# A change to a kernel

A Trainium2 kernel in Tile for eight cores. Each change is traced through the code before it is run; then its result is given, and at the end why.

## The inputs

From the reference program:

~~~python
D_MODEL = 1024
BATCH = 1
SEQ = 1024
DEPTH = 2
GRID_W = 64
CTX_LEN = 256
N_MIXERS = 2
HEAD_DIM = 64
NORM_EPS = 1e-6
ATTN_SCALE = HEAD_DIM ** -0.5
A_HEADS = 16
A_KV_HEADS = 4
A_GROUP = A_HEADS // A_KV_HEADS
A_WIDTH = A_HEADS * HEAD_DIM
A_KV_WIDTH = A_KV_HEADS * HEAD_DIM
A_IN = 2 * A_WIDTH + 2 * A_KV_WIDTH
ROPE_THETA = 10000.0
ROPE_AXIS_DIM = HEAD_DIM // 2
ROPE_HALF = ROPE_AXIS_DIM // 2
Q_BLOCK = 128
B_HEADS = 16
B_WIDTH = B_HEADS * HEAD_DIM
B_IN = 4 * B_WIDTH
WIN_R = 8
WIN_C = 16
N_A_LAYERS = (DEPTH + N_MIXERS - 1) // N_MIXERS
N_B_LAYERS = DEPTH // N_MIXERS
kernel_name = "hybrid_gqa_natten_prefix_dit"
_drawn_inputs = setup_float32
def setup_float32(seed: int = 0) -> dict:
    key = jax.random.key(0)
    ks = jax.random.split(key, 20)
    f32 = jnp.float32
    d = D_MODEL
    nrm = lambda k, shp, s: (jax.random.normal(k, shp, f32) * s)
    return {
        "x": nrm(ks[0], (BATCH, SEQ, d), 1.0),
        "c": nrm(ks[1], (BATCH, d), 1.0),
        "ctx": nrm(ks[2], (BATCH, CTX_LEN, d), 1.0),
        "c_ctx": nrm(ks[3], (d,), 1.0),
        "norm_g": 1.0 + nrm(ks[4], (DEPTH, d), 0.02),
        "w_mod": nrm(ks[5], (DEPTH, d, 3 * d), 0.5 * d ** -0.5),
        "b_mod": nrm(ks[6], (DEPTH, 3 * d), 0.01),
        "a_w_in": nrm(ks[7], (N_A_LAYERS, d, A_IN), d ** -0.5),
        "a_q_norm_g": 1.0 + nrm(ks[8], (N_A_LAYERS, HEAD_DIM), 0.02),
        "a_k_norm_g": 1.0 + nrm(ks[9], (N_A_LAYERS, HEAD_DIM), 0.02),
        "a_w_out": nrm(ks[10], (N_A_LAYERS, A_WIDTH, d), A_WIDTH ** -0.5),
        "b_w_in": nrm(ks[11], (N_B_LAYERS, d, B_IN), d ** -0.5),
        "b_rpb": nrm(ks[12], (N_B_LAYERS, B_HEADS, 2 * WIN_R - 1, 2 * WIN_C - 1), 0.02),
        "b_w_out": nrm(ks[13], (N_B_LAYERS, B_WIDTH, d), B_WIDTH ** -0.5),
        "final_norm_g": 1.0 + nrm(ks[14], (d,), 0.02),
    }
def setup_float32(seed=0):
    import zlib
    import numpy as np
    out = dict(_drawn_inputs(seed))
    spreads = {}
    factors = {'ctx': 3.171,
     'norm_g': 8.0,
     'b_mod': 8.0,
     'a_q_norm_g': 8.0,
     'a_k_norm_g': 8.0,
     'b_rpb': 59.029,
     'final_norm_g': 8.337}
    for name, (base, spread) in spreads.items():
        noise = np.random.default_rng([zlib.crc32(name.encode()), seed]).standard_normal(out[name].shape)
        drawn = base * np.exp(spread * noise) if base else spread * noise
        out[name] = __import__('jax').numpy.asarray(drawn.astype(out[name].dtype))
    for name, factor in factors.items():
        out[name] = (out[name] * factor).astype(out[name].dtype)
    return out
def setup_inputs():
    return {k: jnp.asarray(v).astype(jnp.bfloat16) for k, v in setup_float32(0).items()}
~~~

## The kernel

This version passes the check below. Parts that the changes do not touch are left out, as marked.

~~~python
import numpy as np
import ml_dtypes
from concourse import bass, mybir
F32 = mybir.dt.float32
F32R = mybir.dt.float32r
F16 = mybir.dt.float16
BF = mybir.dt.bfloat16
ACT = mybir.ActivationFunctionType
ALU = mybir.AluOpType
AX = mybir.AxisListType
G8 = [list(range(8))]
NEG = -30000.0
CORES = ("core_a", "core_b", "hbm")
def input_shard_spec():
    return {
        "x": (None, CORES, None),
        "ctx": (None, CORES, None),
        "w_mod": (None, None, CORES),
        "b_mod": (None, CORES),
        "b_rpb": (None, CORES, None, None),
    }
def _tables():
    p = np.arange(128)
    d = p % 64
    axis, half, i = d // 32, (d % 32) // 16, d % 16
# ... lines 26 to 41 left out
    ms = np.where(ok, 0.0, NEG)
# ... lines 43 to 63 left out
LO = [0, 0, 0, 2, 4, 6, 8, 8]
NR = [8, 8, 9, 9, 9, 9, 8, 8]
UL = [(0, 4), (0, 4), (0, 5), (1, 6), (2, 7), (3, 8), (4, 8), (4, 8)]
def kernel(tc, ins, outs):
    nc = tc.nc
    out = outs[0]
    V, S, P, T = nc.vector, nc.scalar, nc.gpsimd, nc.tensor
# ... lines 71 to 76 left out
    with tc.sbuf_pool(name="w", bufs=1) as wp, tc.sbuf_pool(name="k", bufs=1) as kp, \
            tc.sbuf_pool(name="t", bufs=2) as tp, \
            tc.psum_pool(name="pa", bufs=2) as pa, tc.psum_pool(name="pb", bufs=4) as pb:
        def bank(shape, dt=F32, name="bk"):
            return pb.tile(shape, dt, name=name, tag="bk")
        def big(shape, dt=F32, name="bg"):
            return pa.tile(shape, dt, name=name, tag="bg")
        S.preload_act_table_set("natural_log_exp_and_others")
        dma = nc.sync.dma_start
        def after(d, ref):
            tc.add_manual_dep(d.ins, ref.ins.name, mybir.DependencyInfo(
                mybir.DependencyClass.Sync, mybir.DependencyReason.DATA), reason="queue order")
        xci = kp.tile([128, 2, 1024], BF, name="xci", tag="VC")
        xin, cin = xci[:, 0], xci[0:32, 1]
        vec = kp.tile([16, 128], BF, name="vec")
        vec2 = kp.tile([32, 128], BF, name="vec2")
        cb = kp.tile([128, 192], BF, name="cb")
        cf = kp.tile([128, 256], F32, name="cf")
        ch = kp.tile([128, 832], F16, name="ch")
        tab = kp.tile([128, 2, 160], F32, name="tab")
        wm = [wp.tile([128, 8, 384], BF, name="wm0", tag="wm")]
        wa = wp.tile([128, 8, 2560], BF, name="wa", tag="wa")
        wao = wp.tile([128, 8, 1024], BF, name="wao", tag="wao")
        gfb = wp.tile([128, 1024], BF, name="gfb")
        rp = kp.tile([30, 31], BF, name="rp")
# ... lines 102 to 105 left out
        dma(out=cb[:], in_=cb_d[:, :])
        dma(out=vec[0:8, :], in_=ins["c"][0].rearrange("(a b) -> a b", b=128))
        dma(out=vec[8:16, :], in_=ins["c_ctx"][:].rearrange("(a b) -> a b", b=128))
        dma(out=cin, in_=ins["ctx"][0])
        dma(out=xin, in_=ins["x"][0])
        dma(out=wm[0][:], in_=wmv[0])
        dma(out=vec2[0:16, :], in_=ins["norm_g"][:, :].rearrange("l (a b) -> (l a) b", b=128))
        dma(out=vec2[16:22, :], in_=ins["b_mod"][:, :].rearrange("l (a b) -> (l a) b", b=128))
        for u, nm in enumerate(("a_q_norm_g", "a_k_norm_g")):
            dma(out=vec2[22 + u:23 + u, :].rearrange("o (v d) -> o v d", v=2),
                in_=ins[nm][:, :].unsqueeze(1).broadcast_to([1, 2, 64]))
        dma(out=rp[:], in_=ins["b_rpb"][0].rearrange("h a b -> (h a) b"))
        dma(out=ch[:], in_=ch_d[:, :])
        dma(out=cf[:], in_=cf_d[:, :])
        dma(out=wa[:, :, 1024:1280], in_=wav[:, :, 1024:1280])
        idb, idf, idh = cb[:, 0:128], cf[:, 0:128], ch[:, 0:128]
        ones64 = ch[:, 128:192]
        onr = kp.tile([128, 128], F32R, name="onr")
        blr = kp.tile([128, 128], F32R, name="blr")
        one_f = kp.tile([128, 128], F32, name="one_f")
        V.memset(one_f[:], 1.0)
        V.tensor_copy(onr[:], one_f[:])
        V.tensor_copy(blr[:], cf[:, 128:256])
        epsc = kp.tile([128, 1], F32, name="epsc")
        V.memset(epsc[:], 1e-6)
        vps = bank([128, 16], BF, "vps")
        T.transpose(vps[:], vec[:], idb[0:16, 0:16])
        cT = kp.tile([128, 16], F32, name="cT")
        V.tensor_copy(cT[:], vps[:])
        sc = kp.tile([128, 4, 16], F32, name="sc")
        V.tensor_scalar_max(sc[:, 0], cT[:], -44.0)
        S.activation(sc[:, 1], sc[:, 0], ACT.Exp, scale=-1.0)
        S.activation(sc[:, 2], sc[:, 1], ACT.Ln, bias=1.0)
        S.activation(sc[:, 1], sc[:, 2], ACT.Exp, scale=-1.0)
        V.tensor_mul(sc[:, 3], sc[:, 1], cT[:])
        sl = kp.tile([128, 8, 4], F16, name="sl")
        slv = sc[:, 3].rearrange("p (v k) -> p k v", v=2)
        V.tensor_copy(sl[:, :, 0:2], slv)
        V.tensor_sub(sl[:, :, 2:4], slv, sl[:, :, 0:2])
        def matvec(l):
            ps = bank([128, 3, 4], name="mps")
            for s in range(3):
                for k in range(8):
                    T.matmul(ps[:, s, :], wm[l][:, k, 128 * s:128 * s + 128], sl[:, k, :],
                             start=(k == 0), stop=(k == 7))
            return ps
        def modloc(l, ps):
            loc = kp.tile([128, 3, 2], F32, name=f"mloc{l}")
            tmp = kp.tile([128, 3, 2], F32, name=f"mtmp{l}")
            V.tensor_copy(tmp[:], ps[:, :, 0:2])
            V.tensor_add(loc[:], tmp[:], ps[:, :, 2:4])
            V.tensor_add(loc[:], loc[:],
                         vt[:, 16 + 3 * l:19 + 3 * l].unsqueeze(2).broadcast_to([128, 3, 2]))
            al = kp.tile([128, 8, 3, 2], F32, name=f"mall{l}")
            return loc, al
        def modsend(cc, recv, loc, al):
            return cc.remote_dma_broadcast_einops(
                al[:].rearrange("p r s v -> p r (s v)"), loc[:].rearrange("p s v -> p (s v)"),
                remote_sem=recv, repeat="R p f -> S p R f")
        def modfin(l, al):
            m = al[:].rearrange("p r s v -> p (r s) v")
            a = kp.tile([128, 2, 8], F32, name=f"a{l}")
            sh = kp.tile([128, 2, 8], F32, name=f"sh{l}")
            gt = kp.tile([128, 2, 8], F32, name=f"gt{l}")
            gn = (g0T, g1T)[l]
            for v in range(2):
                V.scalar_tensor_tensor(a[:, v], m[:, 8:16, v], 1.0, gn, ALU.add, ALU.mult)
                V.tensor_copy(sh[:, v], m[:, 0:8, v])
                V.tensor_copy(gt[:, v], m[:, 16:24, v])
            return a, sh, gt
        xT = kp.tile([128, 8, 160], F32, name="xT", tag="xT")
        sq0 = tp.tile([128, 8, 160], F32R, name="sq0", tag="x5")
# ... lines 178 to 185 left out
        for k in (0, 4):
            V.tensor_copy(xT[:, k:k + 4, 0:128], xp[:, k:k + 4])
            S.activation(sq0[:, k:k + 4, 0:128], xp[:, k:k + 4], ACT.Square)
        def ssq_mm(ps, sq, k0, n):
            for k in range(k0, k0 + n):
                T.matmul(ps[:], onr[:], sq[:, k, :], start=(k == 0), stop=(k == 7))
        def rstd_from(ps, name):
            lnv = tp.tile([128, 160], F32, name="lnv", tag="lnv")
            rb = kp.tile([128, 160], F32, name=name)
            S.activation(lnv[:], ps[:], ACT.Ln, scale=1.0 / 1024, bias=epsc[:])
            S.activation(rb[:], lnv[:], ACT.Exp, scale=-0.5)
            return rb
        vps2 = bank([128, 32], BF, "vps2")
        T.transpose(vps2[:], vec2[:], idb[0:32, 0:32])
        vt = kp.tile([128, 32], F32, name="vt")
        V.tensor_copy(vt[:], vps2[:])
        g0T, g1T = vt[:, 0:8], vt[:, 8:16]
        mps0 = matvec(0)
        rps0 = bank([128, 160], name="rps")
        ssq_mm(rps0, sq0, 0, 8)
        loc0, al0 = modloc(0, mps0)
        with tc.collective(replica_groups=G8, shared_outs=[al0[:]], sems=1) as cc:
            (recv,) = cc.sems
            inc = modsend(cc, recv, loc0, al0)
            cc.wait_inc(recv, inc, acquire=[al0[:]])
        mtmp = kp.tile([128, 2], F32, name="mtmp")
# ... lines 212 to 214 left out
        h32 = tp.tile([128, 8, 160], F32, name="xn", tag="x5")
        for k in (0, 4):
            V.tensor_mul(h32[:, k:k + 4], xT[:, k:k + 4], rb0[:].unsqueeze(1).broadcast_to([128, 4, 160]))
        KAB = kp.tile([128, 9216], F16, name="KAB", tag="KAB")
        KA = KAB[:, 0:5120].rearrange("p (r g t) -> p r g t", r=8, g=4)
        KB = KAB[:, 5120:9216].rearrange("p (r g t) -> p r g t", r=8, g=4)
        KC = kp.tile([128, 4, 256], F16, name="KC", tag="KC")
        QB = kp.tile([128, 8, 2, 160], F16, name="QB", tag="QB")
        KBC = kp.tile([128, 4, 256], F16, name="KBC")
        for t_, v_ in ((QB, 0.0), (KBC, 1.0), (KB, 1.0)):
            P.memset(t_[64:128], v_)
        wm.append(wp.tile([128, 8, 384], BF, name="wm1", tag="wm"))
# ... lines 227 to 233 left out
        hhi = kp.tile([128, 8, 160], F16, name="hhi", tag="hhi")
        hlo = kp.tile([128, 8, 160], F16, name="hlo", tag="hlo")
# ... lines 236 to 245 left out
        SHUF = [(i + 16) % 32 for i in range(32)]
        gsc = kp.tile([128, 2, 2], F32, name="gsc")
# ... lines 248 to 250 left out
        gtab = kp.tile([128, 2, 2, 160], F32, name="gtab")
        for u in (1, 0):
            for w_ in range(2):
                P.tensor_scalar_mul(gtab[:, u, w_], tab[:, w_], gsc[:, w_, u:u + 1])
        def qk_proj(cols, n):
            ps = bank([128, n, 160], name="qps")
            for k in range(8):
                for m in range(n):
                    w_ = wa[:, k, cols + 128 * m:cols + 128 * m + 128]
                    T.matmul(ps[:, m, :], w_, hhi[:, k], start=(k == 0 and m == 0), stop=False,
                             skip_group_check=True)
                    T.matmul(ps[:, m, :], w_, hlo[:, k], start=False, stop=(k == 7), skip_group_check=True)
            return ps
        def qk_tail(ps, n, u):
            sq = tp.tile([128, n, 160], F32R, name="qsq", tag="qsq")
            S.activation(sq[:], ps[:], ACT.Square)
            ss = bank([128, n, 160], name="ssps")
            T.matmul(ss[:], blr[:], sq[:], start=True, stop=True)
            rs = tp.tile([128, n, 160], F32, name="rs", tag="rs")
            S.activation(rs[:], ss[:], ACT.Ln, scale=1.0 / 64, bias=epsc[:])
            S.activation(rs[:], rs[:], ACT.Exp, scale=-0.5)
            rot = tp.tile([128, n, 160], F32, name="rot", tag="rot")
            qg = tp.tile([128, n, 160], F32, name="qg", tag="qg")
            V.stream_shuffle(rot[:], ps[:], SHUF)
            cosb = gtab[:, u, 0].unsqueeze(1).broadcast_to([128, n, 160])
            sinb = gtab[:, u, 1].unsqueeze(1).broadcast_to([128, n, 160])
            P.tensor_mul(rot[:], rot[:], sinb)
            V.tensor_mul(qg[:], ps[:], cosb)
            V.tensor_add(qg[:], qg[:], rot[:])
            V.tensor_mul(qg[:], qg[:], rs[:])
            return qg
        ks = kp.tile([128, 2, 2, 160], F16, name="ks")
        khi = kp.tile([64, 2, 160], F16, name="khi")
        kg = qk_tail(qk_proj(1024, 2), 2, 1)
        V.tensor_copy(khi[:], kg[0:64])
        S.copy(ks[64:128, :, 1], kg[64:128])
        S.copy(ks[64:128, :, 0], kg[0:64])
        V.tensor_sub(ks[0:64, :, 0], kg[0:64], khi[:])
        V.tensor_sub(ks[0:64, :, 1], kg[64:128], ks[64:128, :, 1])
        vsb = kp.tile([128, 256], F16, name="vsb")
        vcs = kp.tile([32, 256], F16, name="vcs")
        vp = bank([128, 256], name="vp")
        for k in range(8):
            T.matmul(vp[:], hhi[:, k, 0:128], wa[:, k, 1280:1536], start=(k == 0), stop=(k == 7))
        S.copy(vsb[:], vp[:])
        vp2 = bank([32, 256], name="vp2")
        for k in range(8):
            T.matmul(vp2[:], hhi[:, k, 128:160], wa[:, k, 1280:1536], start=(k == 0), stop=(k == 7))
        S.copy(vcs[:], vp2[:])
        VA = kp.tile([128, 8, 256], F16, name="VA", tag="VA")
        VC = kp.tile([32, 8, 256], F16, name="VC", tag="VC")
        loc1, al1 = modloc(1, matvec(1))
        with tc.collective(replica_groups=G8, shared_outs=[KAB[:, 0:5120], VA[:], VC[:], al1[:]], sems=1) as cc:
            (recv,) = cc.sems
            inc = cc.remote_dma_broadcast_einops(
                KA.rearrange("p r g t -> p r (g t)"), ks[:].rearrange("p m a t -> p (m a t)"),
                remote_sem=recv, repeat="R p f -> S p R f")
            inc += cc.remote_dma_broadcast_einops(VA[:], vsb[:], remote_sem=recv, repeat="R p f -> S p R f")
            inc += cc.remote_dma_broadcast_einops(VC[:], vcs[:], remote_sem=recv, repeat="R p f -> S p R f")
            inc += modsend(cc, recv, loc1, al1)
            cc.wait_inc(recv, inc, acquire=[KAB[:, 0:5120], VA[:], VC[:], al1[:]])
        VC2 = kp.tile([128, 2, 256], F16, name="VC2")
        for a in range(4):
            nc.sync.dma_start(out=VC2[32 * a:32 * a + 32], in_=VC[:].rearrange("p (b a) c -> p a b c", a=4)[:, a])
        ctx_k = KA[:, :, :, 128:160].rearrange("p r g t -> p g r t")
        kref = P.tensor_copy(KC[:].rearrange("p g (r t) -> p g r t", r=8), ctx_k)
        for r in range(8):
            V.tensor_copy(KB[0:64, r], KA[64:128, r, :, 0:128])
        V.tensor_copy(KBC[0:64], KC[64:128])
        for d in (
                dma(out=wa[:, :, 1536:2048], in_=wav[:, :, 1536:2048]),
                dma(out=wa[:, :, 2048:2560], in_=wav[:, :, 2048:2560])):
            after(d, kref)
        QA = kp.tile([128, 8, 2, 160], F16, name="QA", tag="QA")
        def q_tail(ps, m0, n):
            qg = qk_tail(ps, n, 0)
            ms = slice(m0, m0 + n)
            S.copy(QA[64:128, ms, 1], qg[64:128])
            S.copy(QA[0:64, ms, 0], qg[0:64])
            V.tensor_sub(QB[0:64, ms, 1], qg[64:128], QA[64:128, ms, 1])
            V.tensor_sub(QB[0:64, ms, 0], qg[0:64], QA[0:64, ms, 0])
            S.copy(QA[64:128, ms, 0], qg[0:64])
            V.tensor_copy(QA[0:64, ms, 1], QA[64:128, ms, 1])
        prev = None
        for m0 in (0, 2, 4, 6):
            ps = qk_proj(128 * m0, 2)
            if prev is not None:
                q_tail(prev, m0 - 2, 2)
            prev = ps
        q_tail(prev, 6, 2)
        for d in (
                dma(out=wao[:], in_=ins["a_w_out"][0].rearrange("(k p) c -> p k c", p=128)),
                dma(out=gfb[:], in_=ins["final_norm_g"][:].rearrange("(o c) -> o c", o=1).broadcast_to([128, 1024]))):
            after(d, kref)
        wbA = wp.tile([128, 8, 2560], BF, name="wbA", tag="wa")
        wbB = wp.tile([128, 8, 512], BF, name="wbB", tag="wm")
        for a, c_ in enumerate((1024, 1536, 0, 512, 2048)):
            after(dma(out=wbA[:, :, 512 * a:512 * a + 512], in_=wbv[:, :, c_:c_ + 512]), kref)
        after(dma(out=wbB[:], in_=wbv[:, :, 2560:3072]), kref)
        def kx(t_, tc_, g, kc):
            if kc < 8:
                return t_[:, kc, g, 0:128]
            return tc_[:, g, 128 * (kc - 8):128 * (kc - 8) + 128]
        zo = kp.tile([128, 8, 160], F16, name="zo")
        m16 = kp.tile([128, 16], F16, name="m16")
        mc16 = kp.tile([128, 4], F16, name="mc16")
        def l0_max(g):
            mx = tp.tile([128, 4, 3], F32, name="mx", tag="mx")
            for jj in range(2):
                m = 2 * g + jj
                for q in range(3):
                    w_ = 512 if q < 2 else 256
                    pp = [bank([128, w_], name="smx") for _ in range(2)]
                    for par in range(2):
                        r_ = slice(64 * par, 64 * par + 64)
                        if q < 2:
                            rhs = (KB, KA)[par][r_, 4 * q:4 * q + 4, g, 0:128]
                        else:
                            rhs = (KBC, KC)[par][r_, g]
                        T.matmul(pp[par][:], QA[r_, m, par, 0:128], rhs, start=True, stop=True)
                    for par in range(2):
                        V.reduce_max(mx[:, 2 * jj + par, q:q + 1], pp[par][:], axis=AX.X)
            V.reduce_max(m16[:, 4 * g:4 * g + 4], mx[:], axis=AX.X)
            ps = bank([128, 256], name="smc")
            for j in range(4):
                T.matmul(ps[32 * j:32 * j + 32], QA[:, 2 * g + j // 2, j % 2, 128:160], KC[:, g],
                         start=True, stop=True)
            V.reduce_max(mc16[:, g:g + 1], ps[:], axis=AX.X)
            pr = bank([128, 512], name="mrow")
            for j in range(4):
                T.matmul(pr[64:65, 128 * j:128 * j + 128], m16[:, 4 * g + j:4 * g + j + 1], idh,
                         start=True, stop=True)
            S.activation(QB[64:65, 2 * g:2 * g + 2, :, 0:128],
                         pr[64:65, :].rearrange("o (a b t) -> o a b t", a=2, b=2), ACT.Copy, scale=-1.0)
            pr2 = bank([128, 128], name="mrow2")
            T.matmul(pr2[64:65, :], mc16[:, g:g + 1], idh, start=True, stop=True)
            S.activation(QB[64:65, 2 * g:2 * g + 2, :, 128:160],
                         pr2[64:65, :].rearrange("o (a b t) -> o a b t", a=2, b=2), ACT.Copy, scale=-1.0)
        def l0_att(g):
            qa = QA[:, 2 * g:2 * g + 2].rearrange("p a b t -> p (a b) t")
            qb = QB[:, 2 * g:2 * g + 2].rearrange("p a b t -> p (a b) t")
            ol = bank([128, 2, 2, 128], name="ol")
            for c2 in range(5):
                st = big([128, 2, 4, 128], name="st")
                for u in range(2):
                    kc = 2 * c2 + u
                    T.matmul(st[:, u], kx(KA, KC, g, kc), qa[:, :, 0:128], start=True, stop=False)
                    T.matmul(st[:, u], kx(KB, KBC, g, kc), qb[:, :, 0:128], start=False, stop=True)
                pt = tp.tile([128, 2, 2, 2, 128], F16, name="pt", tag="pt")
                S.activation(pt[:].rearrange("p u a b t -> p (u a b t)"), st[:].rearrange("p u a t -> p (u a t)"),
                             ACT.Exp)
                for u in range(2):
                    kc = 2 * c2 + u
                    if kc < 8:
                        vv = VA[:, kc, 64 * g:64 * g + 64]
                    else:
                        vv = VC2[:, kc - 8, 64 * g:64 * g + 64]
                    for par in range(2):
                        po = slice(64 * par, 64 * par + 64)
                        T.matmul(ol[po, 0], vv, pt[:, u, :, par, :], start=(kc == 0), stop=(kc == 9),
                                 skip_group_check=True)
                    for par in range(2):
                        po = slice(64 * par, 64 * par + 64)
                        T.matmul(ol[po, 1], ones64, pt[:, u, :, par, :], start=False, stop=(kc == 9),
                                 skip_group_check=True)
            rl = tp.tile([128, 2, 128], F32, name="rl", tag="rl")
            S.activation(rl[:], ol[:, 1], ACT.Ln)
            S.activation(rl[:], rl[:], ACT.Exp, scale=-1.0)
            V.tensor_mul(rl[:], rl[:], sz[:, 2 * g:2 * g + 2, 0:128])
            V.tensor_mul(zo[:, 2 * g:2 * g + 2, 0:128], ol[:, 0], rl[:])
            stc = bank([128, 2, 4, 32], name="stc")
            for u in range(2):
                T.matmul(stc[:, u], kx(KA, KC, g, 8 + u), qa[:, :, 128:160], start=True, stop=False)
                T.matmul(stc[:, u], kx(KB, KBC, g, 8 + u), qb[:, :, 128:160], start=False, stop=True)
            ptc = tp.tile([128, 2, 2, 2, 32], F16, name="ptc", tag="ptc")
            S.activation(ptc[:].rearrange("p u a b t -> p (u a b t)"), stc[:].rearrange("p u a t -> p (u a t)"),
                         ACT.Exp)
            olc = bank([128, 2, 2, 32], name="olc")
            for u in range(2):
                vv = VC2[:, u, 64 * g:64 * g + 64]
                for w_, lh in ((0, vv), (1, ones64)):
                    for par in range(2):
                        po = slice(64 * par, 64 * par + 64)
                        T.matmul(olc[po, w_], lh, ptc[:, u, :, par, :], start=(u == 0 and w_ == 0), stop=(u == 1),
                                 skip_group_check=True)
            rlc = tp.tile([128, 2, 32], F32, name="rlc", tag="rlc")
            S.activation(rlc[:], olc[:, 1], ACT.Ln)
            S.activation(rlc[:], rlc[:], ACT.Exp, scale=-1.0)
            V.tensor_mul(rlc[:], rlc[:], sz[:, 2 * g:2 * g + 2, 128:160])
            V.tensor_mul(zo[:, 2 * g:2 * g + 2, 128:160], olc[:, 0], rlc[:])
        def bias_tables():
            rpf = kp.tile([31, 2, 32], F16, name="rpf")
            rps = bank([31, 2, 32], name="rpps")
            for d in range(2):
                T.matmul(rps[:, d, :], rp[:], cb[0:30, 128 + 32 * d:160 + 32 * d], start=True, stop=True)
            V.tensor_copy(rpf[:], rps[:])
            raw = [kp.tile([128, 64, 30], F16, name=f"raw{d}", tag=f"raw{d}") for d in range(2)]
            for d in range(2):
                bnd = ch[0:31, 320 + 256 * d:576 + 256 * d].rearrange("p (a y) -> p a y", a=2)
                for q4 in range(4):
                    ps = bank([128, 16, 30], name="bps")
                    for c in range(16):
                        cc_ = q4 * 16 + c
                        for rho in range(2):
                            T.matmul(ps[64 * rho:64 * rho + 64, c, :], bnd[:, rho, 63 - cc_:127 - cc_],
                                     rpf[:, 1 - d, 0:30], start=True, stop=True)
                    S.copy(raw[d][:, 16 * q4:16 * q4 + 16], ps[:])
            BTe = kp.tile([128, 2, 14, 64], F16, name="BTe")
            BTi = kp.tile([128, 2, 10, 64], F16, name="BTi")
            BSe = kp.tile([128, 2, 14, 64], F16, name="BSe")
            BSi = kp.tile([128, 2, 832], F16, name="BSi")
            for d, Be in ((0, BTe), (1, BSe)):
                for h in range(2):
                    for rho in range(2):
                        pr = slice(64 * rho, 64 * rho + 64)
                        st = h * 15 + 1 - rho
                        P.tensor_add(Be[pr, h], raw[d][pr, :, st:st + 14].rearrange("p c f -> p f c"),
                                     ch[pr, 192 + 64 * d:256 + 64 * d].unsqueeze(1).broadcast_to([64, 14, 64]))
            P.tensor_copy(BTi[:], BTe[:, :, 2:12])
            P.memset(BTi[:, :, 0], NEG)
            P.memset(BTi[64:128, :, 1], NEG)
            P.memset(BTi[0:64, :, 9], NEG)
            P.memset(BSi[:, :, 576:832], 0.0)
            BSv = BSi[:, :, 0:576].rearrange("p h (e c) -> p h e c", c=64)
            P.tensor_copy(BSv, BSe[:, :, 2:11])
            P.memset(BSv[0:64, :, 8], NEG)
            P.memset(BSv[64:128, :, 0], NEG)
            return BTe, BTi, BSe, BSi
        l0_max(0)
        l0_max(1)
        sz = kp.tile([128, 8, 160], F16, name="sz", tag="sz")
        def silu_from(dst, ps, n):
            zc = kp.tile([128, n], F32, name="zc", tag="zc")
            ze = kp.tile([128, n], F32, name="ze", tag="ze")
            V.tensor_scalar_max(zc[:], ps, -44.0)
            S.activation(ze[:], zc[:], ACT.Exp, scale=-1.0)
            S.activation(ze[:], ze[:], ACT.Ln, bias=1.0)
            S.activation(ze[:], ze[:], ACT.Exp, scale=-1.0)
            V.tensor_mul(dst, ze[:], ps)
# ... lines 490 to 496 left out
        for g in range(4):
# ... lines 498 to 502 left out
            if g == 0:
                a1, sh1, gt1 = modfin(1, al1)
                shx = kp.tile([128, 8, 160], F16, name="shx", tag="hlo")
                P.tensor_copy(shx[:, :, 0:128], sh1[:, 0].unsqueeze(2).broadcast_to([128, 8, 128]))
                P.tensor_copy(shx[:, :, 128:160], sh1[:, 1].unsqueeze(2).broadcast_to([128, 8, 32]))
                gb = kp.tile([128, 1024], F16, name="gb", tag="VC")
                dg = kp.tile([128, 8, 128], F16, name="dg", tag="zc")
                on16 = kp.tile([128, 128], F16, name="on16")
# ... lines 511 to 517 left out
        wbo = kp.tile([128, 8, 1024], BF, name="wbo", tag="KAB")
        dma(out=wbo[:], in_=ins["b_w_out"][0].rearrange("(k p) c -> p k c", p=128))
        x1 = kp.tile([128, 8, 160], F32, name="x1")
        xa = tp.tile([128, 8, 160], F32, name="xa", tag="x5")
        sq1 = tp.tile([128, 8, 160], F32R, name="sq1", tag="x5")
        rps1 = bank([128, 160], name="rps1")
        for m0, n in ((0, 2), (2, 2), (4, 2), (6, 2)):
# ... lines 525 to 529 left out
            for m in range(n):
                for v, sl_ in ((0, slice(0, 128)), (1, slice(128, 160))):
                    V.scalar_tensor_tensor(x1[:, m0 + m, sl_], ps[:, m, sl_], gt0[:, v, m0 + m:m0 + m + 1],
                                           xT[:, m0 + m, sl_], ALU.mult, ALU.add)
                    S.activation(xa[:, m0 + m, sl_], x1[:, m0 + m, sl_], ACT.Copy,
                                 scale=a1[:, v, m0 + m:m0 + m + 1])
            S.activation(sq1[:, m0:m0 + n], x1[:, m0:m0 + n], ACT.Square)
            ssq_mm(rps1, sq1, m0, n)
        wbZ = wp.tile([128, 8, 1024], BF, name="wbZ", tag="wao")
        dma(out=wbZ[:], in_=wbv[:, :, 3072:4096])
        rb1 = rstd_from(rps1, "rb1")
        h1 = kp.tile([128, 8, 160], F16, name="h1")
        for k in range(0, 8, 2):
            V.tensor_mul(xa[:, k:k + 2], xa[:, k:k + 2], rb1[:].unsqueeze(1).broadcast_to([128, 2, 160]))
            V.tensor_add(h1[:, k:k + 2], xa[:, k:k + 2], shx[:, k:k + 2])
        KT = kp.tile([128, 2, 1280], F16, name="KT", tag="xT")
        QT = kp.tile([128, 2, 1024], F16, name="QT", tag="raw0")
        V1 = kp.tile([128, 10, 128], F16, name="V1", tag="hhi")
        for t_, v_ in ((KT, 1.0), (QT, 0.0)):
            V.memset(t_[64:128], v_)
        snd = kp.tile([128, 2, 8, 160], F16, name="snd", tag="QA")
        rcv = kp.tile([128, 2, 8, 160], F16, name="rcv", tag="QB")
        ks1, qs1, kr, qr = snd[:, 0], snd[:, 1], rcv[:, 0], rcv[:, 1]
        vs1 = kp.tile([128, 8, 160], F16, name="vs1", tag="sz")[:]
        vr = kp.tile([128, 8, 160], F16, name="vr", tag="hlo")[:]
        zs1 = kp.tile([128, 8, 128], F16, name="zs1", tag="KC")[:]
        sz1 = kp.tile([128, 8, 128], F16, name="sz1", tag="VA")[:]
        def proj(w_of, n_tok, emit):
            for m0, n in ((0, 3), (3, 3), (6, 2)):
                ps = bank([128, n, n_tok], name="p1")
                for m in range(n):
                    for k in range(8):
                        T.matmul(ps[:, m], w_of(m0 + m, k), h1[:, k, 0:n_tok], start=(k == 0), stop=(k == 7))
                emit(m0, n, ps)
        def a2a(dst, src):
            with tc.collective(replica_groups=G8, shared_outs=[dst], sems=1) as cc:
                (recv,) = cc.sems
                inc = cc.remote_dma_broadcast_einops(dst, src, remote_sem=recv, rearrange="R p S f -> S p R f")
                cc.wait_inc(recv, inc, acquire=[dst])
        def wA(base):
            return lambda m, k: wbA[:, k, base + 128 * m:base + 128 * m + 128]
        proj(wA(0), 160, lambda m0, n, ps: S.copy(ks1[:, m0:m0 + n], ps[:]))
# ... lines 572 to 581 left out
        for h in range(2):
            r_ = slice(64 * h, 64 * h + 64)
            V.tensor_copy(QT[0:64, h].rearrange("p (r t) -> p r t", r=8), qr[r_, :, 0:128])
        proj(lambda m, k: wbZ[:, k, 128 * m:128 * m + 128], 128,
             lambda m0, n, ps: silu_from(zs1[:, m0:m0 + n].rearrange("p a b -> p (a b)"),
                                         ps[:].rearrange("p a b -> p (a b)"), n * 128))
        a2a(sz1, zs1)
        late = wp.tile([128, 16384], F16, name="late", tag="wa")
        wo2 = late[:, 0:8192].rearrange("p (k c) -> p k c", k=8)
        RA = late[:, 8192:16384].bitcast(BF).rearrange("p (r c) -> p r c", r=8)
        ogt = kp.tile([128, 2, 8, 128], F16, name="ogt", tag="raw1")
        og, oT = ogt[:, 0], ogt[:, 1]
        m1 = kp.tile([128, 8, 2], F16, name="m1")
        junk = kp.tile([128, 512], F16, name="junk")
        def l1_max(t):
            inter = 2 <= t <= 5
            w2 = 320 if inter else 256
            c0 = LO[t] // 2
            p1 = [bank([128, 512], name="s1") for _ in range(2)]
            p2 = [bank([128, w2], name="s2") for _ in range(2)]
            for h in range(2):
                r_ = slice(64 * h, 64 * h + 64)
                T.matmul(p1[h][:], qr[r_, t, 0:128], kr[r_, c0:c0 + 4, 0:128], start=True, stop=True)
            for h in range(2):
                r_ = slice(64 * h, 64 * h + 64)
                T.matmul(p2[h][:, w2 - 256:w2], qr[r_, t, 0:128], kr[r_, :, 128:160], start=True, stop=True)
                if inter:
                    T.matmul(p2[h][:, 0:64], qr[r_, t, 0:128], kr[r_, c0 + 4, 0:64], start=True, stop=True)
            for h in range(2):
                mx = tp.tile([128, 2], F32, name="mx1", tag="mx1")
                if inter:
                    b1 = BSi[:, h, 0:512]
                else:
                    e0 = LO[t] - 2 * t + 7 - 1
                    b1 = BSe[:, h, e0:e0 + 8].rearrange("p e c -> p (e c)")
                V.tensor_tensor_reduce(junk[:], p1[h][:], b1, 1.0, -3e38, ALU.add, ALU.max, mx[:, 0:1])
                if inter:
                    V.tensor_tensor_reduce(junk[:, 0:320], p2[h][:], BSi[:, h, 512:832], 1.0, -3e38,
                                           ALU.add, ALU.max, mx[:, 1:2])
                else:
                    V.reduce_max(mx[:, 1:2], p2[h][:], axis=AX.X)
                V.reduce_max(m1[:, t, h:h + 1], mx[:], axis=AX.X)
            pr = bank([128, 256], name="mr1")
            for h in range(2):
                T.matmul(pr[64:65, 128 * h:128 * h + 128], m1[:, t, h:h + 1], idh, start=True, stop=True)
            S.activation(QT[64:65, :, 128 * t:128 * t + 128], pr[64:65, :].rearrange("o (h t) -> o h t", h=2),
                         ACT.Copy, scale=-1.0)
        def l1_att(t):
# ... lines 630 to 634 left out
            for h in range(2):
                st = big([128, nb, 128], name="st1")
                q = QT[:, h, 128 * t:128 * t + 128]
                for i in range(nb):
                    kcol = 128 * (u0 + i) if i < nu else 1024 + 128 * (i - nu)
                    T.matmul(st[:, i], KT[:, h, kcol:kcol + 128], q, start=True, stop=(i >= nu))
                    if i < nu:
                        f0 = 2 * t - 2 * (u0 + i)
                        b_ = BTi[:, h, f0 + 4:f0 + 6] if inter else BTe[:, h, f0 + 6:f0 + 8]
                        T.matmul(st[:, i], idh, b_.rearrange("p f c -> p (f c)"), start=False, stop=True)
                pt = tp.tile([128, 7, 128], F16, name=f"pt1{h}", tag=("pt", "pt1")[h])
                S.activation(pt[:, 0:nb], st[:], ACT.Exp)
                pts.append(pt)
            ol = bank([128, 2, 128], name="ol1")
            for i in range(nb):
                vi = u0 + i if i < nu else 8 + i - nu
                for w_ in range(2):
                    for h in range(2):
                        po = slice(64 * h, 64 * h + 64)
                        lh = (V1[:, vi, po], ones64)[w_]
                        T.matmul(ol[po, w_], lh, pts[h][:, i], start=(i == 0 and w_ == 0), stop=(i == nb - 1),
                                 skip_group_check=True)
            rl = tp.tile([128, 128], F32, name="rl1", tag="rl1")
            S.activation(rl[:], ol[:, 1], ACT.Ln)
            S.activation(rl[:], rl[:], ACT.Exp, scale=-1.0)
            V.tensor_mul(rl[:], rl[:], sz1[:, t])
            V.tensor_mul(og[:, t], ol[:, 0], rl[:])
        l1_max(0)
        l1_max(1)
        vt1 = bank([128, 8, 128], F16, name="vt1")
        vt2 = bank([128, 2, 128], F16, name="vt2")
        for r in range(8):
            T.transpose(vt1[:, r], vr[:, r, 0:128], idh)
        for r in range(8):
            T.transpose(vt2[32 * (r % 4):32 * (r % 4) + 32, r // 4], vr[:, r, 128:160], idh)
        V.tensor_copy(V1[:, 0:8], vt1[:])
        V.tensor_copy(V1[:, 8:10], vt2[:])
        for t in range(8):
            if t < 6:
                l1_max(t + 2)
            l1_att(t)
            (V if t % 4 else P).tensor_mul(wo2[:, t], wbo[:, t], gb[:])
        a2a(oT, og)
        fin = big([128, 2, 512], name="fin")
        for a in range(2):
            for k in range(4):
                T.matmul(fin[:, a, 128 * k:128 * k + 128], x1[:, 4 * a + k, 0:128], idf, start=(k == 0), stop=False,
                         skip_group_check=True)
        for a in range(2):
            for k in range(8):
                T.matmul(fin[:, a], oT[:, k], wo2[:, k, 512 * a:512 * a + 512], start=False, stop=(k == 7),
                         skip_group_check=True)
        ssq = kp.tile([128, 4], F32, name="ssq")
        V.memset(ssq[:], 0.0)
        sqj = kp.tile([128, 512], F16, name="sqj")
        for a in range(2):
            S.activation(sqj[:], fin[:, a], ACT.Square, accum_out=ssq[:, a:a + 1])
        V.tensor_add(ssq[:, 2:3], ssq[:, 0:1], ssq[:, 1:2])
        S.activation(ssq[:, 3:4], ssq[:, 2:3], ACT.Ln, scale=1.0 / 1024, bias=epsc[:])
        S.activation(ssq[:, 3:4], ssq[:, 3:4], ACT.Exp, scale=-0.5)
        res = kp.tile([128, 1024], BF, name="res")
        for a in range(2):
            V.scalar_tensor_tensor(res[:, 512 * a:512 * a + 512], fin[:, a], ssq[:, 3:4],
        gfb[:, 512 * a:512 * a + 512], ALU.mult, ALU.mult)
        with tc.collective(replica_groups=G8, shared_outs=[RA], sems=1) as cc:
            (recv,) = cc.sems
            inc = cc.remote_dma_broadcast_einops(RA, res[:], remote_sem=recv, repeat="R p f -> S p R f")
            cc.wait_inc(recv, inc, acquire=[RA])
        for a in range(2):
            nc.sync.dma_start(out=out[0].rearrange("(r p) c -> p r c", p=128)[:, 4 * a:4 * a + 4],
                              in_=RA[:, 4 * a:4 * a + 4])
~~~

## The check

Each version is built for the chip and then run in the instruction-level simulator with its race detector on. The run must end, and the outputs must be finite and agree with the reference within bounds. A version can fail by a data race, a semaphore race, a deadlock, NaN or inf, wrong values, a read of memory that it has not written, or a refusal by the build. The simulator fills memory that was never written with NaN and refuses most reads of bytes that still belong to an earlier tile. Tile gives a tile its slot at its first write; tiles of one tag take their slots in the order in which the code first writes them, while other ready work may be reordered; a deadlock over slots is found when the kernel is built.

## Change 1, to the kernel above

~~~diff
--- before.py
+++ after.py
@@ -203,6 +203,9 @@
         mps0 = matvec(0)
         rps0 = bank([128, 160], name="rps")
         ssq_mm(rps0, sq0, 0, 8)
+        warm = bank([128, 512], name="warm")
+        for k in range(9):
+            T.matmul(warm[:], idb, xin[:, 0:512], start=True, stop=True)
         loc0, al0 = modloc(0, mps0)
         with tc.collective(replica_groups=G8, shared_outs=[al0[:]], sems=1) as cc:
             (recv,) = cc.sems
@@ -279,14 +282,7 @@
             V.tensor_add(qg[:], qg[:], rot[:])
             V.tensor_mul(qg[:], qg[:], rs[:])
             return qg
-        ks = kp.tile([128, 2, 2, 160], F16, name="ks")
-        khi = kp.tile([64, 2, 160], F16, name="khi")
-        kg = qk_tail(qk_proj(1024, 2), 2, 1)
-        V.tensor_copy(khi[:], kg[0:64])
-        S.copy(ks[64:128, :, 1], kg[64:128])
-        S.copy(ks[64:128, :, 0], kg[0:64])
-        V.tensor_sub(ks[0:64, :, 0], kg[0:64], khi[:])
-        V.tensor_sub(ks[0:64, :, 1], kg[64:128], ks[64:128, :, 1])
+        kps = qk_proj(1024, 2)
         vsb = kp.tile([128, 256], F16, name="vsb")
         vcs = kp.tile([32, 256], F16, name="vcs")
         vp = bank([128, 256], name="vp")
@@ -297,6 +293,14 @@
         for k in range(8):
             T.matmul(vp2[:], hhi[:, k, 128:160], wa[:, k, 1280:1536], start=(k == 0), stop=(k == 7))
         S.copy(vcs[:], vp2[:])
+        ks = kp.tile([128, 2, 2, 160], F16, name="ks")
+        khi = kp.tile([64, 2, 160], F16, name="khi")
+        kg = qk_tail(kps, 2, 1)
+        V.tensor_copy(khi[:], kg[0:64])
+        S.copy(ks[64:128, :, 1], kg[64:128])
+        S.copy(ks[64:128, :, 0], kg[0:64])
+        V.tensor_sub(ks[0:64, :, 0], kg[0:64], khi[:])
+        ks_ref = V.tensor_sub(ks[0:64, :, 1], kg[64:128], ks[64:128, :, 1])
         VA = kp.tile([128, 8, 256], F16, name="VA", tag="VA")
         VC = kp.tile([32, 8, 256], F16, name="VC", tag="VC")
         loc1, al1 = modloc(1, matvec(1))
@@ -309,18 +313,30 @@
             inc += cc.remote_dma_broadcast_einops(VC[:], vcs[:], remote_sem=recv, repeat="R p f -> S p R f")
             inc += modsend(cc, recv, loc1, al1)
             cc.wait_inc(recv, inc, acquire=[KAB[:, 0:5120], VA[:], VC[:], al1[:]])
+        VXa = [tp.tile([128, 4, 576], F16, name="VX", tag="x5") for _ in range(2)]
+        VX2 = kp.tile([128, 2, 576], F16, name="VX2", tag="VX2")
+        def ones_of(t_):
+            return t_[:, :, 0:512].rearrange("p c (g x) -> p c g x", x=128)[:, :, :, 0:64]
+        def v_of(t_):
+            return t_[:, :, 64:576].rearrange("p c (g x) -> p c g x", x=128)[:, :, :, 0:64]
         VC2 = kp.tile([128, 2, 256], F16, name="VC2")
-        for a in range(4):
-            nc.sync.dma_start(out=VC2[32 * a:32 * a + 32], in_=VC[:].rearrange("p (b a) c -> p a b c", a=4)[:, a])
-        ctx_k = KA[:, :, :, 128:160].rearrange("p r g t -> p g r t")
-        kref = P.tensor_copy(KC[:].rearrange("p g (r t) -> p g r t", r=8), ctx_k)
-        for r in range(8):
-            V.tensor_copy(KB[0:64, r], KA[64:128, r, :, 0:128])
-        V.tensor_copy(KBC[0:64], KC[64:128])
+        for t_ in (VXa[0], VXa[1], VX2):
+            P.memset(ones_of(t_), 1.0)
+            P.memset(t_[:, :, 512:576], 1.0)
         for d in (
                 dma(out=wa[:, :, 1536:2048], in_=wav[:, :, 1536:2048]),
                 dma(out=wa[:, :, 2048:2560], in_=wav[:, :, 2048:2560])):
-            after(d, kref)
+            after(d, ks_ref)
+        for a in range(4):
+            dma(out=VC2[32 * a:32 * a + 32], in_=VC[:].rearrange("p (b a) c -> p a b c", a=4)[:, a])
+        ctx_k = KA[:, :, :, 128:160].rearrange("p r g t -> p g r t")
+        kref = P.tensor_copy(KC[:].rearrange("p g (r t) -> p g r t", r=8), ctx_k)
+        for i in range(2):
+            V.tensor_copy(v_of(VXa[i]), VA[:, 4 * i:4 * i + 4].rearrange("p c (g d) -> p c g d", g=4))
+        P.tensor_copy(v_of(VX2), VC2[:].rearrange("p c (g d) -> p c g d", g=4))
+        P.tensor_copy(KBC[0:64], KC[64:128])
+        for r in range(8):
+            P.tensor_copy(KB[0:64, r], KA[64:128, r, :, 0:128])
         QA = kp.tile([128, 8, 2, 160], F16, name="QA", tag="QA")
         def q_tail(ps, m0, n):
             qg = qk_tail(ps, n, 0)
@@ -328,7 +344,7 @@
             S.copy(QA[64:128, ms, 1], qg[64:128])
             S.copy(QA[0:64, ms, 0], qg[0:64])
             V.tensor_sub(QB[0:64, ms, 1], qg[64:128], QA[64:128, ms, 1])
-            V.tensor_sub(QB[0:64, ms, 0], qg[0:64], QA[0:64, ms, 0])
+            P.tensor_sub(QB[0:64, ms, 0], qg[0:64], QA[0:64, ms, 0])
             S.copy(QA[64:128, ms, 0], qg[0:64])
             V.tensor_copy(QA[0:64, ms, 1], QA[64:128, ms, 1])
         prev = None
@@ -356,20 +372,13 @@
         mc16 = kp.tile([128, 4], F16, name="mc16")
         def l0_max(g):
             mx = tp.tile([128, 4, 3], F32, name="mx", tag="mx")
-            for jj in range(2):
-                m = 2 * g + jj
+            for j in range(4):
+                lh = QA[:, 2 * g + j // 2, j % 2, 0:128]
                 for q in range(3):
-                    w_ = 512 if q < 2 else 256
-                    pp = [bank([128, w_], name="smx") for _ in range(2)]
-                    for par in range(2):
-                        r_ = slice(64 * par, 64 * par + 64)
-                        if q < 2:
-                            rhs = (KB, KA)[par][r_, 4 * q:4 * q + 4, g, 0:128]
-                        else:
-                            rhs = (KBC, KC)[par][r_, g]
-                        T.matmul(pp[par][:], QA[r_, m, par, 0:128], rhs, start=True, stop=True)
-                    for par in range(2):
-                        V.reduce_max(mx[:, 2 * jj + par, q:q + 1], pp[par][:], axis=AX.X)
+                    ps = bank([128, 512 if q < 2 else 256], name="smx")
+                    rhs = KA[:, 4 * q:4 * q + 4, g, 0:128] if q < 2 else KC[:, g]
+                    T.matmul(ps[:], lh, rhs, start=True, stop=True)
+                    V.reduce_max(mx[:, j, q:q + 1], ps[:], axis=AX.X)
             V.reduce_max(m16[:, 4 * g:4 * g + 4], mx[:], axis=AX.X)
             ps = bank([128, 256], name="smc")
             for j in range(4):
@@ -390,6 +399,17 @@
             qa = QA[:, 2 * g:2 * g + 2].rearrange("p a b t -> p (a b) t")
             qb = QB[:, 2 * g:2 * g + 2].rearrange("p a b t -> p (a b) t")
             ol = bank([128, 2, 2, 128], name="ol")
+            def vx(kc, par):
+                t_ = VXa[kc // 4][:, kc % 4] if kc < 8 else VX2[:, kc - 8]
+                return t_[:, 128 * g + 64 * (1 - par):128 * g + 64 * (1 - par) + 128]
+            def gated(o_, n_, sl_):
+                rl = tp.tile([128, 2, n_], F32, name="rl", tag=f"rl{n_}")
+                S.activation(rl[0:64], o_[64:128, 0], ACT.Ln)
+                S.activation(rl[64:128], o_[0:64, 1], ACT.Ln)
+                S.activation(rl[:], rl[:], ACT.Exp, scale=-1.0)
+                V.tensor_mul(rl[:], rl[:], sz[:, 2 * g:2 * g + 2, sl_])
+                V.tensor_mul(zo[0:64, 2 * g:2 * g + 2, sl_], o_[0:64, 0], rl[0:64])
+                V.tensor_mul(zo[64:128, 2 * g:2 * g + 2, sl_], o_[64:128, 1], rl[64:128])
             for c2 in range(5):
                 st = big([128, 2, 4, 128], name="st")
                 for u in range(2):
@@ -401,23 +421,10 @@
                              ACT.Exp)
                 for u in range(2):
                     kc = 2 * c2 + u
-                    if kc < 8:
-                        vv = VA[:, kc, 64 * g:64 * g + 64]
-                    else:
-                        vv = VC2[:, kc - 8, 64 * g:64 * g + 64]
                     for par in range(2):
-                        po = slice(64 * par, 64 * par + 64)
-                        T.matmul(ol[po, 0], vv, pt[:, u, :, par, :], start=(kc == 0), stop=(kc == 9),
-                                 skip_group_check=True)
-                    for par in range(2):
-                        po = slice(64 * par, 64 * par + 64)
-                        T.matmul(ol[po, 1], ones64, pt[:, u, :, par, :], start=False, stop=(kc == 9),
-                                 skip_group_check=True)
-            rl = tp.tile([128, 2, 128], F32, name="rl", tag="rl")
-            S.activation(rl[:], ol[:, 1], ACT.Ln)
-            S.activation(rl[:], rl[:], ACT.Exp, scale=-1.0)
-            V.tensor_mul(rl[:], rl[:], sz[:, 2 * g:2 * g + 2, 0:128])
-            V.tensor_mul(zo[:, 2 * g:2 * g + 2, 0:128], ol[:, 0], rl[:])
+                        T.matmul(ol[:, par], vx(kc, par), pt[:, u, :, par, :], start=(kc == 0 and par == 0),
+                                 stop=(kc == 9), skip_group_check=True)
+            gated(ol, 128, slice(0, 128))
             stc = bank([128, 2, 4, 32], name="stc")
             for u in range(2):
                 T.matmul(stc[:, u], kx(KA, KC, g, 8 + u), qa[:, :, 128:160], start=True, stop=False)
@@ -427,17 +434,10 @@
                          ACT.Exp)
             olc = bank([128, 2, 2, 32], name="olc")
             for u in range(2):
-                vv = VC2[:, u, 64 * g:64 * g + 64]
-                for w_, lh in ((0, vv), (1, ones64)):
-                    for par in range(2):
-                        po = slice(64 * par, 64 * par + 64)
-                        T.matmul(olc[po, w_], lh, ptc[:, u, :, par, :], start=(u == 0 and w_ == 0), stop=(u == 1),
-                                 skip_group_check=True)
-            rlc = tp.tile([128, 2, 32], F32, name="rlc", tag="rlc")
-            S.activation(rlc[:], olc[:, 1], ACT.Ln)
-            S.activation(rlc[:], rlc[:], ACT.Exp, scale=-1.0)
-            V.tensor_mul(rlc[:], rlc[:], sz[:, 2 * g:2 * g + 2, 128:160])
-            V.tensor_mul(zo[:, 2 * g:2 * g + 2, 128:160], olc[:, 0], rlc[:])
+                for par in range(2):
+                    T.matmul(olc[:, par], vx(8 + u, par), ptc[:, u, :, par, :], start=(u == 0 and par == 0),
+                             stop=(u == 1), skip_group_check=True)
+            gated(olc, 32, slice(128, 160))
         def bias_tables():
             rpf = kp.tile([31, 2, 32], F16, name="rpf")
             rps = bank([31, 2, 32], name="rpps")
@@ -544,7 +544,7 @@
             V.tensor_add(h1[:, k:k + 2], xa[:, k:k + 2], shx[:, k:k + 2])
         KT = kp.tile([128, 2, 1280], F16, name="KT", tag="xT")
         QT = kp.tile([128, 2, 1024], F16, name="QT", tag="raw0")
-        V1 = kp.tile([128, 10, 128], F16, name="V1", tag="hhi")
+        V1 = kp.tile([128, 10, 192], F16, name="V1", tag="VX2")
         for t_, v_ in ((KT, 1.0), (QT, 0.0)):
             V.memset(t_[64:128], v_)
         snd = kp.tile([128, 2, 8, 160], F16, name="snd", tag="QA")
@@ -648,17 +648,17 @@
             ol = bank([128, 2, 128], name="ol1")
             for i in range(nb):
                 vi = u0 + i if i < nu else 8 + i - nu
-                for w_ in range(2):
-                    for h in range(2):
-                        po = slice(64 * h, 64 * h + 64)
-                        lh = (V1[:, vi, po], ones64)[w_]
-                        T.matmul(ol[po, w_], lh, pts[h][:, i], start=(i == 0 and w_ == 0), stop=(i == nb - 1),
-                                 skip_group_check=True)
+                for h in range(2):
+                    T.matmul(ol[:, h], V1[:, vi, 64 * h:64 * h + 128], pts[h][:, i], start=(i == 0 and h == 0),
+                             stop=(i == nb - 1), skip_group_check=True)
             rl = tp.tile([128, 128], F32, name="rl1", tag="rl1")
-            S.activation(rl[:], ol[:, 1], ACT.Ln)
+            S.activation(rl[0:64], ol[64:128, 0], ACT.Ln)
+            S.activation(rl[64:128], ol[0:64, 1], ACT.Ln)
             S.activation(rl[:], rl[:], ACT.Exp, scale=-1.0)
             V.tensor_mul(rl[:], rl[:], sz1[:, t])
-            V.tensor_mul(og[:, t], ol[:, 0], rl[:])
+            for h in range(2):
+                r_ = slice(64 * h, 64 * h + 64)
+                V.tensor_mul(og[r_, t], ol[r_, h], rl[r_])
         l1_max(0)
         l1_max(1)
         vt1 = bank([128, 8, 128], F16, name="vt1")
@@ -667,8 +667,10 @@
             T.transpose(vt1[:, r], vr[:, r, 0:128], idh)
         for r in range(8):
             T.transpose(vt2[32 * (r % 4):32 * (r % 4) + 32, r // 4], vr[:, r, 128:160], idh)
-        V.tensor_copy(V1[:, 0:8], vt1[:])
-        V.tensor_copy(V1[:, 8:10], vt2[:])
+        V.memset(V1[:, :, 64:128], 1.0)
+        for h in range(2):
+            V.tensor_copy(V1[:, 0:8, 128 * h:128 * h + 64], vt1[:, :, 64 * h:64 * h + 64])
+            V.tensor_copy(V1[:, 8:10, 128 * h:128 * h + 64], vt2[:, :, 64 * h:64 * h + 64])
         for t in range(8):
             if t < 6:
                 l1_max(t + 2)
~~~

### Trace

1. The hunks, in order.
   - Adds `warm`, a "bk" bank, with 9 matmuls on `idb` and `xin`.
   - Moves the K tail (`ks`, `khi`, `kg`) after the V projection; `kps` is held meanwhile.
   - Adds `VXa` (two tiles, tag "x5"), `VX2` (new tag) and ones memsets; weight DMAs now follow `ks_ref`; KB, KBC and VX2 copies go to Pool.
   - Moves one `QB` subtraction to Pool.
   - `l0_max` contracts 128 rows of KA/KC.
   - `l0_att` gains `vx` and `gated`, with tags rl128 and rl32.
   - `V1` becomes [128, 10, 192] under tag "VX2"; `l1_att` and the V1 fill follow.

2. `warm`: [128, 512] F32 is 2048 B, one bank. `start=True, stop=True` on each of the 9 trips clears and overwrites. `xin` and `idb` were loaded by DMA. No reader exists, so its slot is released after the ninth matmul. "bk" has 4 slots; `mps0` and `rps0` are freed by `modloc` and the rstd step, neither waiting on a later bank. Closed.

3. K tail: can the banks run out? `kps`, `vp`, `vp2`, `ssps` make four; `vp` is freed by `S.copy(vsb[:], vp[:])`, then `mps` takes a slot. `ssps` is read by the Ln without needing a fifth bank. `ks` is complete before `ks[:]` is broadcast: four quarters, by two S copies and two V subtractions. Closed.

4. `VXa` in "x5": the order of first writes is sq0, xn, VX0, VX1, xa, sq1, with 2 slots. sq0's reader is `ssq_mm`; xn is consumed making hhi/hlo (partly left out). `xa` and `sq1` wait for the last `l0_att`, whose products precede them. 4·576·2 = 4608 B fits in the 5120 B slot. No cycle appears in the printed lines.

5. The layout of VX. Ones stand at 128g..128g+63 for g = 0..3 and at 512..575; V stands at 64+128g. For g=0, par=0 `vx` gives 64:192 = [v0, ones]; par=1 gives 0:128 = [ones, v0]. For g=3, par=0 gives 448:576 = [v3, ones], whose last block is the 512:576 memset. All bytes are written before reading: chunks 0..3 from `VXa[0]`, 4..7 from `VXa[1]`, 8..9 from `VX2`.

6. Accumulation in `ol`: [2, 2, 128] F32 is one bank. Only kc=0, par=0 has start, with 128 output partitions, so all four quadrants' bits are cleared; par=1 at kc=0 then overwrites its disjoint 256 columns, and kc=1..9 accumulate. This matches the first idiom the Trainium skill gives on its PSUM page for groups sharing a bank. `olc` does the same over u=0,1.

7. `gated`: par 0 has V in rows 0:64 and sums in 64:128; par 1 is the reverse. `rl[0:64]` takes Ln of `o_[64:128, 0]`, and `rl[64:128]` takes `o_[0:64, 1]`. Both halves are written before the Exp. Each product has one PSUM and one SBUF input. Values agree with the removed code.

8. `l0_max`: is the score right? QA rows 0:64 and 64:128 both hold rounded q for either parity; KA holds klo above and khi below. The product is qhi·(klo+khi), a maximum closer to the full score than before. For j=0, q=0 N is 512, for q=2 it is 256. A maximum slightly different from the true one still cancels in the softmax.

9. Pool moves: KB and KBC sources are SBUF, so Pool's ban on PSUM is not touched. `P.tensor_copy(KB[0:64, r], KA[64:128, ...])` shifts partitions; the Trainium skill does not say that Pool's operands must share a start. The KB memset wrote 64:128, the copies write 0:64, so no byte is shared. The `QB` subtraction reads SBUF at partition 0 throughout. Tile supplies the cross-engine waits. `after(d, ks_ref)` names a completed-earlier V instruction, so no cycle.

10. `V1`: the blocks are [v_h0, ones, v_h1]; h=0 takes 0:128, h=1 takes 64:192. The memset covers 64:128 and the copies cover 0:64 and 128:192 for chunks 0..9. `ol[:, h]` starts once, at i=0, h=0. In `l1_att` lines 630 to 634 are left out, but nb, u0 and nu are not altered.

11. Space: "VX2" is a new kp slot of max(2·576·2, 10·192·2) = 3840 B; tag "hhi" stays at 2560 because `hhi` itself needs it. rl128 and rl32 equal the old rl and rlc. Is there room?
   - w pool: wm 8192 (wbB), wa 40960, wao 16384, gfb 2048: 67584.
   - t pool, per buffer: x5 5120, lnv 640, qsq/rs/rot/qg 5120, mx 48, pt 2048, pt1 1792, ptc 512, rl 1024+256, rl1 512, mx1 8: 17080; twice is 34160.
   - k pool, printed tiles through sl: VC 4096, vec/vec2 512, cb 384, cf 1024, ch 1664, tab 1280, rp 62, onr/blr/one_f 1536, epsc 4, cT/sc/sl 384: 10946.
   - modulation 864, xT 5120, vt/mtmp/rb0/rb1 1416, KAB 18432, KC 2048, QB 5120, KBC 2048, hhi/hlo 5120, gsc/gtab 2576: running total 53690.
   - ks/khi 1920, vsb/vcs 1024, VA 4096, VC2 1024, QA 5120, zo 2560, m16/mc16 40, rpf 128, raw0/raw1 8192 (QT, ogt), bias tables 13056, sz 2560: 93410.
   - zc 2048 (dg), ze 1536 at least, on16 256, x1 5120, h1 2560, m1/junk/ssq/sqj/res 4144: 109074.

12. The old total is 67584 + 34160 + 109074 = 210818 B. The Trainium skill's SBUF page leaves about 208 KiB per partition after the descriptor scratch, that is 212992 B, so the passing version fits with 2174 B to spare. Adding 3840 gives 214658 B, 1666 B over, before padding and any tile in the left-out lines. Could sharing under one default tag reduce it? `rb0` and `rb1` sharing would return 640 B and the small modulation tiles a few hundred; the sum stays above. Tiles of fewer partitions (khi, vcs) still take their bytes on all 128.

13. Weighing: the arithmetic, bank use, slots and deadlock questions close in steps 2 to 10. The only fault is the space sum, met at build on every schedule. Its uncertainty lies in the approximate limit and unseen details of the allocator. The forecast is a build refusal for lack of SBUF.

Verdict before the run: the build refuses it (chance of passing: 40 in 100).

### Result

The version was refused by the build.

~~~text
ValueError: Not enough space for pool "t" with 33.4375 kb per partition, max_allocated=0 in MemoryType.SB. There was 31.0625 kb per partition left
Pool allocated at kernel.py:88
~~~

## Trying a fix

Steps 11 and 12 found it: pool "t" wants 33.4375 kb, 31.0625 are left, so 2432 B are missing against 3840 B for tag "VX2". Both tenants need existing slots: `VX2` can follow dead `VA`, and `V1` can return to "hhi", which costs 1280 B.

~~~diff
--- before.py
+++ after.py
@@ -315,5 +315,5 @@
             cc.wait_inc(recv, inc, acquire=[KAB[:, 0:5120], VA[:], VC[:], al1[:]])
         VXa = [tp.tile([128, 4, 576], F16, name="VX", tag="x5") for _ in range(2)]
-        VX2 = kp.tile([128, 2, 576], F16, name="VX2", tag="VX2")
+        VX2 = kp.tile([128, 2, 576], F16, name="VX2", tag="VA")
         def ones_of(t_):
             return t_[:, :, 0:512].rearrange("p c (g x) -> p c g x", x=128)[:, :, :, 0:64]
@@ -321,5 +321,5 @@
             return t_[:, :, 64:576].rearrange("p c (g x) -> p c g x", x=128)[:, :, :, 0:64]
         VC2 = kp.tile([128, 2, 256], F16, name="VC2")
-        for t_ in (VXa[0], VXa[1], VX2):
+        for t_ in (VXa[0], VXa[1]):
             P.memset(ones_of(t_), 1.0)
             P.memset(t_[:, :, 512:576], 1.0)
@@ -334,4 +334,6 @@
         for i in range(2):
             V.tensor_copy(v_of(VXa[i]), VA[:, 4 * i:4 * i + 4].rearrange("p c (g d) -> p c g d", g=4))
+        P.memset(ones_of(VX2), 1.0)
+        P.memset(VX2[:, :, 512:576], 1.0)
         P.tensor_copy(v_of(VX2), VC2[:].rearrange("p c (g d) -> p c g d", g=4))
         P.tensor_copy(KBC[0:64], KC[64:128])
@@ -545,5 +547,5 @@
         KT = kp.tile([128, 2, 1280], F16, name="KT", tag="xT")
         QT = kp.tile([128, 2, 1024], F16, name="QT", tag="raw0")
-        V1 = kp.tile([128, 10, 192], F16, name="V1", tag="VX2")
+        V1 = kp.tile([128, 10, 192], F16, name="V1", tag="hhi")
         for t_, v_ in ((KT, 1.0), (QT, 0.0)):
             V.memset(t_[64:128], v_)
~~~

Dropping the 3840 B slot turns the 2432 B shortage into 1408 B spare; "hhi" grows from 2560 to 3840 B, leaving 128 B. `VX2` takes 2304 B of the 4096 B "VA" slot, first written after the copies that read `VA`; `sz1` follows the last `l0_att`. The new risk is a slot wait, or a fault elsewhere that the refusal hid, such as the Pool copies across partitions. Neither shows in the printed lines. Chance of passing: 82 in 100.

The patched version passed the check.

The run confirms that the patch cures the space fault; it was not run on a chip, and the 128 B margin is derived, not measured. It gives up an overlap: the ones memsets of `VX2` can no longer precede the copies out of `VA`. So "Neither shows in the printed lines" is false for the slot wait. "Both tenants need existing slots" is too strong, since bytes could be freed elsewhere: `sqj` sharing with `junk` would give back 1024 of the 2432 B, though not enough by itself.

## Why change 1 failed

The rule comes from the message: a pool must fit in what the pools opened before it leave. Pool "t" did not grow, since each `VXa` tile fits an "x5" slot and rl128 and rl32 replace rl and rlc at equal size.

Before the change `V1` took 2560 B under "hhi", a slot that `hhi` needs anyway, so it cost nothing. No "VX2" slot existed.

On a chip. The build refuses this version, so no program exists and nothing reaches a chip.

The trace in hindsight. Steps 11 and 12 decided it: a new slot against a nearly full SBUF.

Step 11's 34160 is a correct sum of raw bytes but too small for the pool: the message has 34240. Padding `mx` from 48 to 64 and `mx1` from 8 to 32 B likely accounts for the 80. Step 7's "Each product has one PSUM and one SBUF input" holds only for the two products into `zo`; the product of `rl` with `sz` reads two SBUF tensors, which changes nothing in the verdict.

Step 12's "2174 B to spare" is false: it was 1408. Its "1666 B over", stated before padding and hidden tiles, became 2432.

The result does not confirm 212992 B as the limit, and 766 B separates the trace's excess from the message's. Those sums, and step 4's x5 readers, rest partly on left-out lines. The patched version keeps the rest of the change, and its pass bears out for the check that steps 2 to 10 hid no second fault.

To carry over. When a change gives a tile a new tag in a one-buffer pool of a nearly full SBUF, add the largest tile of that tag in full. Credit the old tag with nothing if another tile of the same size or larger still holds it.
